# A change to a kernel

A Trainium2 kernel in Tile. Each change is traced through the code before it is run; then its result is given, and at the end why.

## The inputs

From the reference program:

~~~python
D_MODEL = 2048
BATCH = 1
SEQ = 256
DEPTH = 2
HEAD_DIM = 64
SGU_WIDTH = D_MODEL // 2
N_SGU_HEADS = SGU_WIDTH // HEAD_DIM
SGU_HEAD_DIM = SGU_WIDTH // N_SGU_HEADS
CHUNK = 128
ATTN_WIDTH = D_MODEL - SGU_WIDTH
N_Q_HEADS = ATTN_WIDTH // HEAD_DIM
N_KV_HEADS = 4
GROUP = N_Q_HEADS // N_KV_HEADS
WINDOW = 128
BLOCK = 128
NUM_BUCKETS = 32
MAX_DISTANCE = 128
IN_WIDTH = 2 * SGU_WIDTH + N_Q_HEADS * HEAD_DIM + 2 * N_KV_HEADS * HEAD_DIM
D_FF = -(-8 * D_MODEL // (3 * 256)) * 256
EPS = 1e-6
NEG_INF = -1e30
kernel_name = "hybrid_sgu_swa_sink_trunk"
_drawn_inputs = setup_inputs
def setup_inputs(seed: int = 0) -> dict:
    key = jax.random.key(seed)
    ks = jax.random.split(key, 20)
    f32 = jnp.float32
    nrm = lambda k, shape, sc: jax.random.normal(k, shape, f32) * sc
    gain = lambda k, shape: 1.0 + 0.02 * jax.random.normal(k, shape, f32)
    return {
        "x": jax.random.normal(ks[0], (BATCH, SEQ, D_MODEL), f32),
        "rel_bias": nrm(ks[1], (NUM_BUCKETS, N_Q_HEADS), 0.1),
        "norm1_g": gain(ks[2], (DEPTH, D_MODEL)),
        "w_in": nrm(ks[3], (DEPTH, D_MODEL, IN_WIDTH), D_MODEL ** -0.5),
        "sgu_norm_g": gain(ks[4], (DEPTH, N_SGU_HEADS, SGU_HEAD_DIM)),
        "sgu_w": nrm(ks[5], (DEPTH, N_SGU_HEADS, CHUNK, CHUNK), CHUNK ** -0.5),
        "sgu_b": gain(ks[6], (DEPTH, N_SGU_HEADS, CHUNK)),
        "q_norm_g": gain(ks[7], (DEPTH, HEAD_DIM)),
        "k_norm_g": gain(ks[8], (DEPTH, HEAD_DIM)),
        "sinks": nrm(ks[9], (DEPTH, N_Q_HEADS), 0.5),
        "out_norm_a": gain(ks[10], (DEPTH, SGU_WIDTH)),
        "out_norm_b": gain(ks[11], (DEPTH, ATTN_WIDTH)),
        "w_out": nrm(ks[12], (DEPTH, D_MODEL, D_MODEL), D_MODEL ** -0.5),
        "norm2_g": gain(ks[13], (DEPTH, D_MODEL)),
        "w_gate": nrm(ks[14], (DEPTH, D_MODEL, D_FF), D_MODEL ** -0.5),
        "w_up": nrm(ks[15], (DEPTH, D_MODEL, D_FF), D_MODEL ** -0.5),
        "w_down": nrm(ks[16], (DEPTH, D_FF, D_MODEL), D_FF ** -0.5),
    }
def setup_inputs(seed=0):
    import zlib
    import numpy as np
    out = dict(_drawn_inputs(seed))
    spreads = {}
    factors = {'sgu_norm_g': 7.437,
     'sgu_b': 4.959,
     'q_norm_g': 4.72,
     'k_norm_g': 4.646,
     'out_norm_a': 3.962,
     'out_norm_b': 3.755,
     'norm2_g': 3.852,
     'sinks': 5.55}
    for name, (base, spread) in spreads.items():
        noise = np.random.default_rng([zlib.crc32(name.encode()), seed]).standard_normal(out[name].shape)
        drawn = base * np.exp(spread * noise) if base else spread * noise
        out[name] = __import__('jax').numpy.asarray(drawn.astype(out[name].dtype))
    for name, factor in factors.items():
        out[name] = (out[name] * factor).astype(out[name].dtype)
    return out
~~~

## The kernel

This version passes the check below.

~~~python
import itertools
import math
from contextlib import ExitStack
import numpy as np
import concourse.bass as bass
import concourse.tile as tile
from concourse import mybir
from concourse.masks import make_identity
from concourse._compat import with_exitstack
F32 = mybir.dt.float32
F32R = mybir.dt.float32r
BF16 = mybir.dt.bfloat16
AF = mybir.ActivationFunctionType
ALU = mybir.AluOpType
AX = mybir.AxisListType
PSUM = bass.MemoryType.PSUM
P = 128
D = 2048
SEQ = 256
NTOK = SEQ // P
L = 2
HD = 64
NH = 16
NKV = 4
GRP = NH // NKV
WIN = 128
NBUCKET = 32
MAXDIST = 128
SW = 1024
DFF = 5632
NB = 512
KT = D // P
EPS = 1e-6
NEG = -1e30
NI = 3584 // NB
NFF = DFF // NB
ND = D // NB
S_BLOCKS = (1, 2, 3, 4, 5, 6, 7, 8, 9, 10)
GU_BLOCKS = tuple(b for b in range(NFF) if b not in S_BLOCKS)
CHUNK = (2, 3)
ACT_TILES = 8
HALVES = 30 * len(S_BLOCKS)
STD_UNITS = 8 * NFF + 16 * len(GU_BLOCKS)
TAIL = 16
WARM = 12
UNIT_AT = (7, 10, 13, 16, 20, 24)
KV_NORM = (13, 0)
Q_STEPS = 30
Q_FROM = 6
Q_UNITS = (18, 24)
Q1_AT = 6
SPATIAL_AT = ((5, 8), (6, 9))
U_AT = (((3, 6), (2, 3)), ((2, 6), (2, 3)))
END_AT = (((22, 26), (30, 32)), ((26, 28), (30, 32)))
C_G1 = 0
C_G2 = C_G1 + KT
C_GA = C_G2 + KT
C_GB = C_GA + KT // 2
C_SB = C_GB + KT // 2
C_SK = C_SB + NH
C_QG = C_SK + NH
C_KG = C_QG + 1
C_L = C_KG + 1
@with_exitstack
def trunk(ctx, tc, x, xt, w_in, w_q, w_out, w_gate, w_up, w_down, sgu_w, sgu_g, consts,
          band, out):
    nc = tc.nc
    cp = ctx.enter_context(tc.tile_pool(name="cp", bufs=1))
    wp = ctx.enter_context(tc.tile_pool(name="wp", bufs=1))
    tp = ctx.enter_context(tc.tile_pool(name="tp", bufs=8))
    zp = ctx.enter_context(tc.tile_pool(name="zp", bufs=8))
    ap = ctx.enter_context(tc.tile_pool(name="ap", bufs=2))
    sp = ctx.enter_context(tc.tile_pool(name="sp", bufs=4))
    pa = ctx.enter_context(tc.tile_pool(name="pa", bufs=5, space=PSUM))
    pd = ctx.enter_context(tc.tile_pool(name="pd", bufs=2, space=PSUM))
    pm = ctx.enter_context(tc.tile_pool(name="pm", bufs=1, space=PSUM))
    def f(t):
        return t.bitcast(F32)
    def raw_load(src, parts=1):
        raw = wp.tile([P, 2, NB], F32, tag="raw", name="raw", bufs=7)
        n = 2 // parts
        for i in range(parts):
            nc.sync.dma_start(raw[:, i * n : (i + 1) * n, :], src[:, i * n : (i + 1) * n, :])
        return raw
    def split2(raw):
        wh = wp.tile([P, 2, NB], F32R, tag="wh", name="wh", bufs=5)
        wl = wp.tile([P, 2, NB], F32R, tag="wl", name="wl", bufs=4)
        step = 2 if clock[0] > 1 else 1
        for j in range(0, 2, step):
            src = raw[:, j : j + step, :]
            nc.scalar.copy(wh[:, j : j + step, :], src)
            nc.vector.tensor_tensor(
                wl[:, j : j + step, :], src, f(wh[:, j : j + step, :]), ALU.subtract
            )
        return wh, wl
    clock = [0]
    serial = itertools.count()
    pending = []
    def later(delay, fn):
        pending.append((clock[0] + delay, next(serial), fn))
    def tick(w=1.0):
        clock[0] += w
        due = sorted((e for e in pending if e[0] <= clock[0]), key=lambda e: e[:2])
        pending[:] = [e for e in pending if e[0] > clock[0]]
        for e in due:
            e[2]()
    def new_acc(pool=pa, tag="acc"):
        return [pool.tile([P, NB], F32, tag=tag, name=f"{tag}{t}") for t in range(NTOK)]
    turns = itertools.count()
    solo = [False]
    def small_ps(shape, name):
        if solo[0]:
            return pm.tile(shape, F32, tag="sm", name=name)
        pool, tag = ((pm, "sm"), (pd, "dacc"), (pd, "dacc"), (pa, "acc"))[next(turns) % 4]
        return pool.tile(shape, F32, tag=tag, name=name)
    def mm3(acc, ah, al, wh, wl, first, last, again=False):
        nc.tensor.matmul(acc, ah, wh, start=first, stop=False, skip_group_check=again)
        nc.tensor.matmul(acc, ah, wl, start=False, stop=False, skip_group_check=again)
        nc.tensor.matmul(acc, al, wh, start=False, stop=last, skip_group_check=again)
    def unit(src, acts, acc, first, last, again=False):
        raw = raw_load(src, 2 if clock[0] < 4 else 1)
        wh, wl = split2(raw)
        for j in range(2):
            act, aj = acts[j]
            for t in range(NTOK):
                ts = slice(t * P, (t + 1) * P)
                mm3(
                    acc[t], act[:, 0, aj, ts], act[:, 1, aj, ts], wh[:, j, :], wl[:, j, :],
                    first and j == 0, last and j == 1, again,
                )
        tick()
    def product(srcs, pairs):
        acc = new_acc(pd, "dacc") if solo[0] else new_acc()
        n = len(srcs)
        for i, src in enumerate(srcs):
            unit(src, [(pairs[i], 0), (pairs[i], 1)], acc, i == 0, i == n - 1)
            yield
        return acc
    def run(steps, each=lambda: None):
        while True:
            try:
                next(steps)
            except StopIteration as e:
                return e.value
            each()
    cst = cp.tile([P, L, C_L], F32, tag="cst", name="cst")
    nc.sync.dma_start(cst, consts)
    junk = zp.tile([P, NB], BF16, tag="z", name="junk")
    nc.vector.memset(junk, 1.0)
    heat = small_ps([P, NB], "heat")
    for i in range(WARM):
        nc.tensor.matmul(heat, junk[:, :P], junk, start=i == 0, stop=i == WARM - 1)
    mhalf = cp.tile([P, 16], F32, tag="mhalf", name="mhalf")
    nc.vector.memset(mhalf, -0.5)
    tab = cp.tile([P, 16], F32, tag="tab", name="tab")
    nc.scalar.copy(tab, mhalf)
    ident = cp.tile([P, P], F32, tag="ident", name="ident")
    make_identity(nc, ident)
    def small(shape, name):
        return sp.tile(shape, F32, tag=name, name=name)
    anchor = [None]
    def inv_rms(ss, n, width):
        ms = small([P, n], f"ms{n}")
        nc.vector.tensor_scalar(ms, ss, 1.0 / width, EPS, ALU.mult, ALU.add)
        r = small([P, n], f"ir{n}")
        anchor[0] = nc.gpsimd.tensor_tensor(r, ms, mhalf[:, :n], ALU.pow)
        return r
    def split_gain(ps, lay, col, tag):
        pair = tp.tile([P, 2, 2, SEQ], F32R, tag=tag, name=tag)
        for j in range(2):
            g = cst[:, lay, col + j : col + j + 1]
            nc.scalar.activation(pair[:, 0, j, :], ps[:, j, :], AF.Copy, scale=g)
            nc.vector.scalar_tensor_tensor(
                pair[:, 1, j, :], ps[:, j, :], g, f(pair[:, 0, j, :]), ALU.mult, ALU.subtract
            )
        return pair
    def transpose_pair(blocks, ps=None):
        ps = small_ps([P, 2, SEQ], "ps_t") if ps is None else ps
        for j in range(2):
            for t in range(NTOK):
                nc.tensor.transpose(
                    ps[:, j, t * P : (t + 1) * P], blocks[t][:, j * P : (j + 1) * P], ident
                )
        return ps
    def sum_sq(dst, src):
        void = zp.tile([P, NB], BF16, tag="z", name="void")
        nc.scalar.activation(void[:, : src.free_size()], src, AF.Square, accum_out=dst)
    def finish_rms(ss, width):
        tot = small([P, NTOK], "tot")
        nc.vector.tensor_reduce(tot, ss, AX.X, ALU.add)
        r = inv_rms(tot, NTOK, width)
        return [r[:, t : t + 1] for t in range(NTOK)]
    def head_inv(zs, n, then):
        sqs = []
        for z in zs:
            sq = zp.tile([P, NB], F32, tag="z", name="sq")
            nc.scalar.activation(sq[:, : n * HD], z, AF.Square)
            sqs.append(sq)
        def power():
            ss = small([P, NTOK * n], f"hs{n}")
            for t, sq in enumerate(sqs):
                nc.vector.tensor_reduce(
                    ss[:, t * n : (t + 1) * n],
                    sq[:, : n * HD].rearrange("p (h d) -> p h d", d=HD), AX.X, ALU.add,
                )
            r = inv_rms(ss, NTOK * n, HD)
            later(1.5, lambda: then([r[:, t * n : (t + 1) * n] for t in range(NTOK)]))
        later(1, power)
    def bc(a, n):
        return a.unsqueeze(2).to_broadcast([P, a.shape[1], n])
    xres = cp.tile([P, NTOK, D], F32, tag="xres", name="xres")
    pairs1 = []
    ss1 = small([P, NTOK, ND], "ss4")
    def gained(ps, lay, col):
        g = zp.tile([P, 2, SEQ], F32, tag="z", name="g")
        for j in range(2):
            nc.scalar.activation(
                g[:, j, :], ps[:, j, :], AF.Copy, scale=cst[:, lay, col + j : col + j + 1]
            )
        return g
    def extend(g, pool, tag):
        q = g.rearrange("p j (t c) -> p (j t) c", t=NTOK)
        e = zp.tile([P, 4, P], F32, tag="z", name="e")
        nc.vector.tensor_tensor(
            e[:, 0:2, :], q[:, 0::3, :], q[:, 1:2, :].to_broadcast([P, 2, P]), ALU.subtract
        )
        nc.vector.scalar_tensor_tensor(
            e[:, 2, :], e[:, 0, :], -1.0, q[:, 3, :], ALU.mult, ALU.subtract
        )
        nc.vector.scalar_tensor_tensor(
            e[:, 3, :], e[:, 2, :], -1.0, q[:, 2, :], ALU.mult, ALU.subtract
        )
        x = pool.tile([P, 2, 4, P], F32R, tag=tag, name="ext", bufs=8)
        nc.scalar.copy(x[:, 0], e)
        nc.vector.tensor_tensor(x[:, 1], e, f(x[:, 0]), ALU.subtract)
        return x
    def combine(ps, lay, col, ext):
        g = gained(ps, lay, col)
        pair = tp.tile([P, 2, 2, SEQ], F32R, tag="hT", name="hT")
        nc.scalar.copy(pair[:, 0], g)
        nc.vector.tensor_tensor(pair[:, 1], g, f(pair[:, 0]), ALU.subtract)
        ext.append(extend(g, ap, "big"))
        return pair
    def seven(src, pairs, ext, out, end=lambda sg: None):
        bank = [pa.tile([P, NB], F32, tag="acc", name=f"m{i}") for i in range(5)]
        def s_unit(raw, m, i, op, first, last):
            wh, wl = split2(raw)
            for j in range(2):
                ah, al = (op(2 * i + j, h) for h in range(2))
                mm3(
                    bank[m], ah, al, wh[:, j, :], wl[:, j, :], first and j == 0,
                    last and j == 1, m in (0, 2),
                )
            tick(0.5)
        def a_op(k, t):
            return lambda p, h: pairs[p][:, h, k, t * P : (t + 1) * P]
        def e_op(n):
            return lambda p, h: ext[p][:, h, n, :]
        kept = []
        for i in range(4):
            b11 = raw_load(src(0, 0, i))
            b12 = raw_load(src(0, 1, i))
            b22 = raw_load(src(1, 1, i))
            t2 = ap.tile([P, 2, NB], F32, tag="spt", name="t2", bufs=4)
            first, last = i == 0, i == 3
            s_unit(b11, 0, i, a_op(0, 0), first, last)
            yield
            nc.vector.tensor_tensor(b11, b11, b12, ALU.add)
            nc.vector.tensor_tensor(t2, b11, b22, ALU.add)
            s_unit(b11, 1, i, e_op(1), first, last)
            yield
            nc.vector.tensor_tensor(b12, b12, b22, ALU.add)
            s_unit(t2, 3, i, e_op(2), first, last)
            nc.gpsimd.dma_start(t2, src(1, 0, i), accum_op=ALU.add)
            yield
            s_unit(b22, 4, i, e_op(3), first, last)
            yield
            s_unit(b12, 2, i, e_op(0), first, last)
            yield
            kept.append(t2)
        m0, c12, c21, c22 = (
            zp.tile([P, NB], F32, tag="z", name=v) for v in ("m0", "c12", "c21", "c22")
        )
        nc.scalar.copy(m0, bank[0])
        nc.vector.tensor_tensor(m0, bank[3], m0, ALU.add)
        yield
        def add(out, x, y):
            nc.vector.tensor_tensor(out, x, y, ALU.add)
        steps = {
            0: lambda: add(c21, bank[2], m0),
            1: lambda: (nc.scalar.copy(bank[2], c21), add(c12, bank[1], m0)),
            2: lambda: (add(c22, bank[1], c21), add(c12, bank[4], c12)),
            5: lambda: out(0, bank[0], m0, c12),
        }
        for i in range(8):
            if i < 4:
                s_unit(raw_load(src(1, 0, i)), 0, i, a_op(1, 0), False, i == 3)
            else:
                s_unit(kept[i - 4], 2, i - 4, a_op(1, 1), False, i == 7)
            yield
            steps.get(i, lambda: None)()
        later(1, lambda: out(1, bank[2], c21, c22))
        end([m0, c21])
        yield
    def q_product(lay, pairs, ext):
        q = {"k": 0}
        q["steps"] = seven(
            lambda r, c, i: w_q[lay, c, i, r], pairs, ext, lambda *a: q["out"](*a)
        )
        return q
    def q_to(q, share):
        while q["k"] < min(share, 1) * Q_STEPS:
            solo[0] = True
            next(q["steps"])
            q["k"] += 1
            solo[0] = q["k"] < Q_STEPS
    ext1 = []
    def first_pair(p, pairs=pairs1, ext=ext1):
        xr = zp.tile([P, 2, SEQ], F32, tag="z", name="xr")
        nc.sync.dma_start(xr, xt[:, 2 * p : 2 * p + 2, :])
        pairs.append(split_gain(xr, 0, C_G1 + 2 * p, "hT"))
        later(1.5, lambda: ext.append(extend(gained(xr, 0, C_G1 + 2 * p), tp, "aT")))
    def load_x(t, h, ss=ss1):
        c = slice(h * D // 2, (h + 1) * D // 2)
        nc.sync.dma_start(xres[:, t, c], x[t * P : (t + 1) * P, c])
        for n in range(2 * h, 2 * h + 2):
            sum_sq(ss[:, t, n : n + 1], xres[:, t, n * NB : (n + 1) * NB])
    for p in range(2):
        first_pair(p)
    for p in range(2, KT // 2):
        later(p - 1, lambda p=p: first_pair(p))
    for i in range(2 * NTOK):
        later(8 + 3 * i, lambda i=i: load_x(i // 2, i % 2))
    now_q = q_product(0, pairs1, ext1)
    for lay in range(L):
        layer = {}
        def begin(lay=lay, layer=layer, ss1=ss1):
            layer["rstd1"] = finish_rms(ss1, D)
            nsink = small([P, NH], "nsink")
            nc.vector.tensor_scalar(nsink, cst[:, lay, C_SK : C_SK + NH], -1.0, None, ALU.mult)
            layer["nsink"] = nsink
            nr = small([P, NTOK], "nr")
            layer["nrstd1"] = [nr[:, t : t + 1] for t in range(NTOK)]
            for t in range(NTOK):
                nc.vector.tensor_scalar(
                    layer["nrstd1"][t], layer["rstd1"][t], -1.0, None, ALU.mult
                )
        zkv = []
        kT = zp.tile([P, 2, SEQ], F32, tag="z", name="kT")
        def kv_norm(acc, lay=lay, layer=layer, zkv=zkv, kT=kT):
            kd = []
            zz = ap.tile([P, NTOK, NB], F32, tag="big", name="zkv", bufs=8)
            for t in range(NTOK):
                zkv.append(zz[:, t])
                if lay > 0:
                    nc.scalar.activation(zz[:, t], acc[t], AF.Copy, scale=layer["rstd1"][t])
                else:
                    nc.scalar.copy(zz[:, t], acc[t])
            def scaled(inv):
                for t in range(NTOK):
                    k = zp.tile([P, NKV, HD], F32, tag="z", name="k")
                    kin = zkv[t][:, : NKV * HD].rearrange("p (h d) -> p h d", d=HD)
                    nc.vector.tensor_tensor(k, kin, bc(inv[t], HD), ALU.mult)
                    kd.append(k.rearrange("p h d -> p (h d)"))
            def to_T():
                ps = transpose_pair(kd)
                nc.scalar.activation(kT, ps, AF.Copy, scale=cst[:, lay, C_KG : C_KG + 1])
            def norm():
                if lay == 0:
                    for t in range(NTOK):
                        nc.scalar.mul(zkv[t], zkv[t], layer["rstd1"][t])
                head_inv([z[:, : NKV * HD] for z in zkv], NKV, scaled)
                later(5, to_T)
            later(KV_NORM[lay], norm)
        qT = [
            ap.tile([P, 4, SEQ], F32, tag="big", name=f"qT{b}", bufs=8) for b in range(2)
        ]
        qz = ([], [])
        def q_out(t, psum, z, c, layer=layer, qz=qz):
            nc.scalar.activation(z, psum, AF.Copy, scale=layer["rstd1"][t])
            qz[0].append(z)
            qz[1].append(c)
        def q_norm(b, lay=lay, layer=layer, qT=qT, qz=qz):
            qn = qz[b]
            if b == 1:
                for t in range(NTOK):
                    nc.scalar.mul(qn[t], qn[t], layer["nrstd1"][t])
            def scaled(inv):
                for t in range(NTOK):
                    z3 = qn[t].rearrange("p (h d) -> p h d", d=HD)
                    nc.vector.tensor_tensor(z3, z3, bc(inv[t], HD), ALU.mult)
            head_inv(qn, 8, scaled)
            def to_T(c):
                ps = transpose_pair([qn[t][:, 2 * c * P : (2 * c + 2) * P] for t in range(NTOK)])
                nc.scalar.activation(
                    qT[b][:, 2 * c : 2 * c + 2, :], ps, AF.Copy,
                    scale=cst[:, lay, C_QG : C_QG + 1],
                )
            for c in range(2):
                later(3 + 2 * c, lambda c=c: to_T(c))
        ssb = small([P, NTOK, 2], "ssb")
        ob = {}
        bias = {}
        pairs_b = [None] * NKV
        def load_bias(g, bias=bias):
            bt = ap.tile([P, GRP, SEQ], F32, tag="big", name="bias", bufs=8)
            nc.gpsimd.dma_start(bt, band[g])
            bias[g] = bt
        def attend(gp, t, i0, n, zkv=zkv, kT=kT, qT=qT, ob=ob, bias=bias, layer=layer):
            nk = (t + 1) * P
            nh = 2 * n
            isl = slice(i0, i0 + n)
            nsink = layer["nsink"].rearrange("p (g i) -> p g i", i=GRP)[:, 2 * gp : 2 * gp + 2, isl]
            s = ap.tile([P, 2, n, nk], F32, tag="spt", name="s", bufs=4)
            ps = [small_ps([P, n, nk], f"ps_s{r}") for r in range(2)]
            for i in range(n):
                for r in range(2):
                    rows = slice(HD * r, HD * r + HD)
                    nc.tensor.matmul(
                        ps[r][:, i, :], qT[gp][rows, i0 + i, t * P : (t + 1) * P], kT[rows, gp, :nk],
                        start=True, stop=True,
                    )
            for r in range(2):
                nc.vector.scalar_tensor_tensor(
                    s[:, r], ps[r], 1.0 / math.sqrt(HD), bias[2 * gp + r][:, isl, SEQ - nk :],
                    ALU.mult, ALU.add,
                )
            def row(name):
                return small([P, 2 * GRP], name)[:, :nh].rearrange("p (r i) -> p r i", r=2)
            m, nm, es, den, rden = (row(v) for v in ("m", "nm", "es", "den", "rden"))
            nc.vector.tensor_reduce(m, s, AX.X, ALU.max)
            nc.vector.scalar_tensor_tensor(nm, m, -1.0, nsink, ALU.mult, ALU.min)
            nc.vector.tensor_tensor(es, nm, nsink, ALU.subtract)
            def exps():
                for r in range(2):
                    for i in range(n):
                        nc.scalar.activation(
                            s[:, r, i], s[:, r, i], AF.Exp, bias=nm[:, r, i : i + 1],
                            accum_out=den[:, r, i : i + 1],
                        )
                nc.scalar.activation(es, es, AF.Exp)
            s8 = s.rearrange("p r i (b k) -> p (r i b) k", k=P)
            pts = []
            def turn():
                pt = ap.tile([P, 8, P], F32, tag="spt", name="pt", bufs=4)
                pts.append(pt)
                for half in range(2):
                    pst = small_ps([P, 4, P], "ps_p")
                    for i in range(4):
                        nc.tensor.transpose(pst[:, i, :], s8[:, 4 * half + i, :], ident)
                    nc.scalar.copy(pt[:, 4 * half : 4 * half + 4], pst)
            def weigh():
                pt = pts[0]
                nc.vector.tensor_tensor(rden, den, es, ALU.add)
                nc.vector.reciprocal(rden, rden)
                pv = small_ps([P, 2, n, HD], "ps_v")
                for r in range(2):
                    cols = slice((NKV + 2 * gp + r) * HD, (NKV + 2 * gp + r + 1) * HD)
                    for i in range(n):
                        for b in range(t + 1):
                            nc.tensor.matmul(
                                pv[:, r, i], pt[:, (r * n + i) * (t + 1) + b, :], zkv[b][:, cols],
                                start=b == 0, stop=b == t,
                            )
                if (gp, t) not in ob:
                    ob[gp, t] = zp.tile([P, NB], F32, tag="z", name="ob")
                o4 = ob[gp, t].rearrange("p (r i d) -> p r i d", r=2, d=HD)[:, :, isl]
                nc.vector.tensor_tensor(
                    o4, pv, rden.unsqueeze(3).to_broadcast([P, 2, n, HD]), ALU.mult
                )
            later(1, exps)
            later(2.95, turn)
            later(5, weigh)
        def attend_end(gp, r, lay=lay, ob=ob, ssb=ssb, pairs_b=pairs_b):
            if r == 0:
                for t in range(NTOK):
                    sum_sq(ssb[:, t, gp : gp + 1], ob[gp, t])
            g = 2 * gp + r
            ps = transpose_pair([ob[gp, t][:, r * 2 * P : (r + 1) * 2 * P] for t in range(NTOK)])
            pairs_b[g] = split_gain(ps, lay, C_GB + 2 * g, "aT")
        gate = {}
        def v_gate(b, acc, lay=lay, layer=layer, gate=gate):
            wm = ap.tile([P, 8, P], F32, tag="big", name="wm", bufs=8)
            with tc.issue_after(layer["anchor"].ins):
                nc.gpsimd.dma_start(wm, sgu_w[lay, :, 8 * b : 8 * b + 8, :])
            nc.gpsimd.affine_select(
                out=wm, in_=wm, pattern=[[0, 8], [1, P]], compare_op=ALU.is_ge, fill=0.0,
                base=0, channel_multiplier=-1,
            )
            gb = zp.tile([P, NB], F32, tag="z", name="gb")
            nc.gpsimd.dma_start(gb, sgu_g[lay, b * NB : (b + 1) * NB].partition_broadcast(P))
            v = ap.tile([P, NTOK, NB], F32, tag="big", name="v", bufs=8)
            vh = v.rearrange("p c (h d) -> p h c d", d=HD)
            gate[b] = v
            def spatial(half):
                hs = slice(4 * half, 4 * half + 4)
                ps = small_ps([P, 4, NTOK, HD], "ps_g")
                for h in range(4):
                    nc.tensor.matmul(
                        ps[:, h], wm[:, 4 * half + h, :], vh[:, 4 * half + h],
                        start=True, stop=True,
                    )
                sb = cst[:, lay, C_SB + 8 * b + 4 * half : C_SB + 8 * b + 4 * half + 4]
                for t in range(NTOK):
                    nc.vector.tensor_tensor(vh[:, hs, t], ps[:, :, t], bc(sb, HD), ALU.add)
            for t in range(NTOK):
                nc.scalar.activation(v[:, t], acc[t], AF.Gelu, scale=layer["rstd1"][t])
            def scaled(inv):
                for t in range(NTOK):
                    v3 = v[:, t].rearrange("p (h d) -> p h d", d=HD)
                    nc.vector.tensor_tensor(v3, v3, bc(inv[t], HD), ALU.mult)
                    nc.vector.tensor_tensor(v[:, t], v[:, t], gb, ALU.mult)
            head_inv([v[:, t] for t in range(NTOK)], 8, scaled)
            for half in range(2):
                later(SPATIAL_AT[lay][half], lambda half=half: spatial(half))
        ssa = small([P, NTOK, 2], "ssa")
        pairs_a = []
        def u_gated(b, acc, lay=lay, layer=layer, gate=gate, ssa=ssa, pairs_a=pairs_a):
            us = []
            for t in range(NTOK):
                u = zp.tile([P, NB], F32, tag="z", name="u")
                nc.scalar.activation(u, acc[t], AF.Gelu, scale=layer["rstd1"][t])
                us.append(u)
            def gated():
                for t, u in enumerate(us):
                    nc.vector.tensor_tensor(u, u, gate[b][:, t], ALU.mult)
            def squares():
                for t, u in enumerate(us):
                    sum_sq(ssa[:, t, b : b + 1], u)
            later(1, gated)
            later(2, squares)
            def to_T(c):
                ps = transpose_pair([us[t][:, 2 * c * P : (2 * c + 2) * P] for t in range(NTOK)])
                pairs_a.append(split_gain(ps, lay, C_GA + 4 * b + 2 * c, "aT"))
            for c in range(2):
                later(U_AT[lay][b][c], lambda c=c: to_T(c))
        def norm_block(n, ss, pairs, lay, col, ext=None):
            def to_T(c):
                lo = n * NB + 2 * c * P
                ps = pm.tile([P, 2, SEQ], F32, tag="sm", name="ps_n")
                transpose_pair([xres[:, t, lo : lo + 2 * P] for t in range(NTOK)], ps)
                at = col + 4 * n + 2 * c
                pairs.append(
                    split_gain(ps, lay, at, "hT") if ext is None else combine(ps, lay, at, ext)
                )
            for c in range(2):
                later(2 + c, lambda c=c: to_T(c))
            for t in range(NTOK):
                sum_sq(ss[:, t, n : n + 1], xres[:, t, n * NB : (n + 1) * NB])
        def block(nb, lay=lay, pairs=pairs1):
            return product([w_in[lay, nb, c] for c in range(KT // 2)], pairs)
        now_q["out"] = q_out
        count = [ND * 2 if lay > 0 else -Q_FROM]
        def with_q(q=now_q, count=count, lay=lay):
            count[0] += 1
            if count[0] > 0:
                q_to(q, count[0] / Q_UNITS[lay])
        later(1 if lay > 0 else 21, begin)
        kv_norm(run(block(4), with_q))
        acc = run(block(2), with_q)
        layer["anchor"] = anchor[0]
        v_gate(0, acc)
        if lay == 0:
            v_gate(1, run(block(3), with_q))
        later(1, lambda q_norm=q_norm: q_norm(0))
        later(Q1_AT, lambda q_norm=q_norm: q_norm(1))
        for g in range(2):
            load_bias(g)
        units = [(gp, t, i0, n) for gp in range(2) for t, i0, n in ((0, 0, GRP), (1, 0, 2), (1, 2, 2))]
        for i, (gp, t, i0, n) in enumerate(units):
            at = UNIT_AT[i]
            later(at, lambda gp=gp, t=t, i0=i0, n=n, attend=attend: attend(gp, t, i0, n))
            if i == 2:
                for g in range(2, NKV):
                    later(at, lambda g=g, load_bias=load_bias: load_bias(g))
        for gp in range(2):
            for r in range(2):
                later(END_AT[lay][gp][r], lambda gp=gp, r=r, attend_end=attend_end: attend_end(gp, r))
        rstds = {}
        def finish_mixed(kind, ss, rstds=rstds):
            rstds[kind] = finish_rms(ss, SW)
        later(END_AT[lay][1][0] + 1, lambda ssb=ssb, finish_mixed=finish_mixed: finish_mixed("b", ssb))
        if lay > 0:
            v_gate(1, run(block(3)))
        for b in range(2):
            u_gated(b, run(block(b)))
        later(3, lambda ssa=ssa, finish_mixed=finish_mixed: finish_mixed("a", ssa))
        ss2 = small([P, NTOK, ND], "ss4")
        pairs2 = []
        ext2 = []
        def part(kind, n, rstds=rstds):
            pairs, base = (pairs_b, NKV) if kind == "b" else (pairs_a, 0)
            acc = new_acc()
            for c in range(NKV):
                unit(w_out[lay, n, base + c], [(pairs[c], 0), (pairs[c], 1)], acc, c == 0, c == NKV - 1)
                yield
            for t in range(NTOK):
                xs = xres[:, t, n * NB : (n + 1) * NB]
                nc.vector.scalar_tensor_tensor(
                    xs, acc[t], rstds[kind][t], xs, ALU.mult, ALU.add
                )
        early = [part("a", n) for n in range(2)]
        for p in early:
            next(p)
            next(p)
        for p in early:
            run(p)
        for n in range(2, ND):
            run(part("a", n))
        for n in range(ND):
            run(part("b", n))
            norm_block(n, ss2, pairs2, lay, C_G2, ext2)
        rstd2 = finish_rms(ss2, D)
        nr = small([P, NTOK], "nr")
        nrstd2 = [nr[:, t : t + 1] for t in range(NTOK)]
        def negate(rstd2=rstd2, nrstd2=nrstd2):
            for t in range(NTOK):
                nc.vector.tensor_scalar(nrstd2[t], rstd2[t], -1.0, None, ALU.mult)
        later(2, negate)
        ss1 = small([P, NTOK, ND], "ss4")
        pairs1 = []
        ext1 = []
        final_out = lay == L - 1
        pairs_f = {}
        def act_T(b, c, sg, pairs_f=pairs_f):
            ps = pm.tile([P, 2, SEQ], F32, tag="sm", name="ps_f")
            transpose_pair([sg[t][:, 2 * c * P : (2 * c + 2) * P] for t in range(NTOK)], ps)
            pair = tp.tile([P, 2, 2, SEQ], F32R, tag="aT", name="aT")
            nc.scalar.copy(pair[:, 0], ps)
            nc.vector.tensor_tensor(pair[:, 1], ps, f(pair[:, 0]), ALU.subtract)
            pairs_f.setdefault(b, []).append(pair)
        held = []
        live = [0]
        def release(live=live, held=held, act_T=act_T):
            while held and live[0] < ACT_TILES:
                live[0] += 1
                act_T(*held.pop(0))
        def act_later(b, sg, held=held, release=release):
            for c in range(2):
                def ready(c=c):
                    held.append((b, c, sg))
                    release()
                later(2 + c, ready)
        def gated(t, psum, sg, c, rstd2=rstd2, nrstd2=nrstd2):
            nc.scalar.activation(sg, psum, AF.Silu, scale=rstd2[t])
            nc.vector.scalar_tensor_tensor(sg, c, nrstd2[t], sg, ALU.mult, ALU.mult)
        def s_block(b, lay=lay, pairs2=pairs2, ext2=ext2, gated=gated, act_later=act_later):
            return seven(
                lambda r, c, i: (w_gate, w_up)[c][lay, b, i, r], pairs2, ext2, gated,
                lambda sg: act_later(b, sg),
            )
        seven_done = [False]
        def s_stream(s_block=s_block):
            for b in S_BLOCKS:
                yield from s_block(b)
        seeds = []
        left = [NFF]
        def even(b, w, lay=lay, pairs2=pairs2):
            acc = new_acc(pd, "dacc")
            for i in range(4):
                for q in range(2):
                    acts = [(pairs2[2 * i + j], q) for j in range(2)]
                    unit(w[lay, b, i, q], acts, acc, i == 0 and q == 0, i == 3 and q == 1)
                    yield True
            return acc
        def gate_up(b, even=even, act_later=act_later, seeds=seeds, left=left):
            acc = yield from even(b, w_gate)
            sg = []
            for t in range(NTOK):
                s = zp.tile([P, NB], F32, tag="z", name="sg")
                nc.scalar.activation(s, acc[t], AF.Silu, scale=rstd2[t])
                sg.append(s)
            acc = yield from even(b, w_up)
            for t in range(NTOK):
                nc.vector.scalar_tensor_tensor(
                    sg[t], acc[t], rstd2[t], sg[t], ALU.mult, ALU.mult
                )
                later(1.5 + 0.5 * t, lambda t=t: left[0] < NFF or seeds[0](0, t))
            act_later(b, sg)
        accs = {}
        full = {}
        def seed(n, t, accs=accs, final_out=final_out, seven_done=seven_done):
            if (n, t) not in accs:
                on_pa = seven_done[0] and (final_out or n == 1)
                pool, tag = (pa, "acc") if on_pa else (pd, "dacc")
                accs[n, t] = pool.tile([P, NB], F32, tag=tag, name=f"{tag}{t}")
                nc.scalar.copy(accs[n, t], xres[:, t, n * NB : (n + 1) * NB])
        seeds.append(seed)
        def flush(t, full=full):
            if t in full:
                full.pop(t)()
        def turn_over(t, token, nxt, full=full, flush=flush, seed=seed):
            if full.get(t) is token:
                flush(t)
                if nxt is not None:
                    seed(nxt, t)
        def down(blocks, lay=lay, pairs_f=pairs_f, norm_block=norm_block, ss1=ss1, pairs1=pairs1, ext1=ext1, left=left, live=live, release=release, accs=accs, full=full, seed=seed, flush=flush, turn_over=turn_over):
            left[0] -= len(blocks)
            final = left[0] == 0
            last = final and lay == L - 1
            def out_of(n, t, acc):
                parts = 2 if last and n == ND - 1 else 1
                w = NB // parts
                for i in range(parts):
                    cs = slice(n * NB + i * w, n * NB + (i + 1) * w)
                    xs = xres[:, t, cs]
                    nc.scalar.copy(xs, acc[:, i * w : (i + 1) * w])
                    if last:
                        nc.sync.dma_start(out[t * P : (t + 1) * P, cs], xs)
                if t == NTOK - 1 and final and lay < L - 1:
                    norm_block(n, ss1, pairs1, lay + 1, C_G1, ext1)
            for n in range(ND):
                for t in range(NTOK):
                    if seven_done[0] and (last or n == 1):
                        seed(n, t)
                        flush(t)
                    else:
                        flush(t)
                        seed(n, t)
                if seven_done[0] and n < (ND - 1 if last else 2):
                    for t in range(NTOK):
                        seed(n + 1, t)
                acc = [accs.pop((n, t)) for t in range(NTOK)]
                for k, b in enumerate(blocks):
                    for c in range(2):
                        pair = pairs_f[b][c]
                        unit(
                            w_down[lay, b, n, c], [(pair, 0), (pair, 1)], acc,
                            False, k == len(blocks) - 1 and c == 1, True,
                        )
                        if n == ND - 1:
                            live[0] -= 1
                            release()
                        yield True
                end = final and n == ND - 1
                for t in range(NTOK):
                    token = lambda n=n, t=t, acc=acc: out_of(n, t, acc[t])
                    full[t] = token
                    if end:
                        flush(t)
                    else:
                        nxt = (n + 1) % ND
                        later(1 + 0.5 * t, lambda t=t, token=token, nxt=nxt: turn_over(t, token, nxt))
        def std_stream(gate_up=gate_up, down=down, pairs_f=pairs_f, left=left):
            gus = list(GU_BLOCKS)
            downed = set()
            while left[0]:
                full = [b for b in sorted(pairs_f) if len(pairs_f[b]) == 2 and b not in downed]
                rest = left[0] == len(full)
                if len(full) >= (CHUNK[0] if downed else 1) or rest:
                    blocks = full[: CHUNK[1]]
                    downed.update(blocks)
                    yield from down(blocks)
                elif gus:
                    yield from gate_up(gus.pop(0))
                else:
                    yield False
        other = std_stream()
        done = 0
        for k, _ in enumerate(s_stream()):
            while done * HALVES < (k + 1) * (STD_UNITS - TAIL) and next(other, False):
                done += 1
        seven_done[0] = True
        if lay < L - 1:
            now_q = q_product(lay + 1, pairs1, ext1)
        done = -2 * ND
        for went in other:
            if not went:
                tick()
                continue
            done += 1
            if lay < L - 1 and done > 0:
                q_to(now_q, done / Q_UNITS[1])
def _bucket(dist):
    n = np.maximum(dist, 0)
    exact = NBUCKET // 2
    nf = np.maximum(n, 1).astype(np.float32)
    large = exact + (
        np.log(nf / np.float32(exact)) / np.float32(math.log(MAXDIST / exact))
        * np.float32(NBUCKET - exact)
    ).astype(np.int32)
    return np.where(n < exact, n, np.minimum(large, NBUCKET - 1))
def _blocks(w):
    l, k, n = w.shape
    return np.ascontiguousarray(
        w.reshape(l, k // (2 * P), 2, P, n // NB, NB).transpose(0, 4, 1, 3, 2, 5)
    )
def _parities(w):
    l, k, n = w.shape
    return w.reshape(l, k // (4 * P), 2, 2, P, n // NB, NB).transpose(0, 5, 1, 3, 4, 2, 6)
def _cols(g):
    return g.reshape(-1, P).T
def kernel(**inputs):
    import concourse.bacc as bacc
    from concourse.bass_utils import run_bass_kernel_spmd
    a = {k: np.asarray(v) for k, v in inputs.items()}
    x = a["x"].reshape(SEQ, D)
    xt = x.T.reshape(KT, P, SEQ).transpose(1, 0, 2)
    consts = np.concatenate(
        [
            np.concatenate(
                [
                    _cols(a["norm1_g"][l]),
                    _cols(a["norm2_g"][l]),
                    _cols(a["out_norm_a"][l]),
                    _cols(a["out_norm_b"][l]),
                    a["sgu_b"][l].T,
                    np.broadcast_to(a["sinks"][l], (P, NH)),
                    np.concatenate([a["q_norm_g"][l]] * 2)[:, None],
                    np.concatenate([a["k_norm_g"][l]] * 2)[:, None],
                ],
                axis=1,
            )[:, None]
            for l in range(L)
        ],
        axis=1,
    )
    dist = np.arange(P)[:, None] + P - np.arange(SEQ)[None]
    valid = (dist >= 0) & (dist < WIN)
    band = np.where(valid[..., None], a["rel_bias"][_bucket(dist)], np.float32(NEG))
    band = band.transpose(2, 0, 1).reshape(NKV, GRP, P, SEQ).transpose(0, 2, 1, 3)
    q0, q1 = 2 * SW, 2 * SW + NH * HD
    wq = a["w_in"][:, :, q0:q1].reshape(L, D, 2, 2, GRP, HD).transpose(0, 1, 2, 4, 3, 5)
    w_in = np.concatenate([a["w_in"][:, :, :q0], a["w_in"][:, :, q1:]], axis=2)
    down = a["w_down"].reshape(L, NFF, 2, 2, P, ND, NB).transpose(0, 1, 5, 2, 4, 3, 6)
    arrays = {
        "x": x,
        "xt": xt,
        "w_in": _blocks(w_in),
        "w_q": _parities(wq.reshape(L, D, NH * HD)),
        "w_out": _blocks(a["w_out"]),
        "w_gate": _parities(a["w_gate"]),
        "w_up": _parities(a["w_up"]),
        "w_down": down,
        "sgu_w": a["sgu_w"].transpose(0, 3, 1, 2),
        "sgu_g": a["sgu_norm_g"].reshape(L, SW),
        "consts": consts,
        "band": band,
    }
    arrays = {f"in_{k}_dram": np.ascontiguousarray(v) for k, v in arrays.items()}
    nc = bacc.Bacc("TRN2", target_bir_lowering=False, num_devices=1, dynamic_dma_scratch_size=4096)
    args = [
        nc.dram_tensor(k, v.shape, mybir.dt.from_np(v.dtype), kind="ExternalInput").ap()
        for k, v in arrays.items()
    ]
    args.append(nc.dram_tensor("out_0_dram", (SEQ, D), F32, kind="ExternalOutput").ap())
    with tile.TileContext(nc) as tc:
        trunk(tc, *args)
    r = run_bass_kernel_spmd(nc, [arrays], core_ids=[0])
    return r.results[0]["out_0_dram"].reshape(1, SEQ, D)
~~~

## The check

Each version is built for the chip and then run in the instruction-level simulator with its race detector on. The run must end, and the outputs must be finite and agree with the reference within bounds. A version can fail by a data race, a semaphore race, a deadlock, NaN or inf, wrong values, a read of memory that it has not written, or a refusal by the build. The simulator fills memory that was never written with NaN and refuses most reads of bytes that still belong to an earlier tile. Tile gives a tile its slot at its first write; tiles of one tag take their slots in the order in which the code first writes them, while other ready work may be reordered; a deadlock over slots is found when the kernel is built.

## Change 1, to the kernel above

~~~diff
--- before.py
+++ after.py
@@ -43,15 +43,19 @@
 STD_UNITS = 8 * NFF + 16 * len(GU_BLOCKS)
 TAIL = 16
 WARM = 12
-UNIT_AT = (7, 10, 13, 16, 20, 24)
+UNIT_AT = (8, 11, 14, 17, 21, 25)
 KV_NORM = (13, 0)
 Q_STEPS = 30
-Q_FROM = 6
-Q_UNITS = (18, 24)
+Q_FROM = 8
+Q_UNITS = (16, 24)
 Q1_AT = 6
-SPATIAL_AT = ((5, 8), (6, 9))
-U_AT = (((3, 6), (2, 3)), ((2, 6), (2, 3)))
-END_AT = (((22, 26), (30, 32)), ((26, 28), (30, 32)))
+Q_T = (((4, 6), (6, 9)), ((4, 6), (4, 7)))
+SPATIAL_AT = (((5, 8), (6, 9)), ((6, 9), (7, 10)))
+U_AT = (((2, 5), (2, 3)), ((3, 7), (2, 3)))
+END_AT = (((23, 27), (31, 33)), ((22, 27), (31, 33)))
+FF_FIRST = 3
+EXT_AT = 5
+GATE_LOAD = ((14, 23), (5, 15))
 C_G1 = 0
 C_G2 = C_G1 + KT
 C_GA = C_G2 + KT
@@ -315,11 +319,17 @@
             q["k"] += 1
             solo[0] = q["k"] < Q_STEPS
     ext1 = []
+    xrs = [None]
     def first_pair(p, pairs=pairs1, ext=ext1):
-        xr = zp.tile([P, 2, SEQ], F32, tag="z", name="xr")
-        nc.sync.dma_start(xr, xt[:, 2 * p : 2 * p + 2, :])
+        if p % 2 == 0:
+            xrs[0] = ap.tile([P, 4, SEQ], F32, tag="big", name="xr", bufs=8)
+            if p > 0:
+                nc.sync.dma_start(xrs[0], xt[:, 2 * p : 2 * p + 4, :])
+        xr = xrs[0][:, 2 * (p % 2) : 2 * (p % 2) + 2, :]
+        if p < 2:
+            nc.sync.dma_start(xr, xt[:, 2 * p : 2 * p + 2, :])
         pairs.append(split_gain(xr, 0, C_G1 + 2 * p, "hT"))
-        later(1.5, lambda: ext.append(extend(gained(xr, 0, C_G1 + 2 * p), tp, "aT")))
+        later(EXT_AT + 0.5 * p, lambda: ext.append(extend(gained(xr, 0, C_G1 + 2 * p), tp, "aT")))
     def load_x(t, h, ss=ss1):
         c = slice(h * D // 2, (h + 1) * D // 2)
         nc.sync.dma_start(xres[:, t, c], x[t * P : (t + 1) * P, c])
@@ -397,7 +407,7 @@
                     scale=cst[:, lay, C_QG : C_QG + 1],
                 )
             for c in range(2):
-                later(3 + 2 * c, lambda c=c: to_T(c))
+                later(Q_T[lay][b][c], lambda c=c: to_T(c))
         ssb = small([P, NTOK, 2], "ssb")
         ob = {}
         bias = {}
@@ -479,9 +489,9 @@
             ps = transpose_pair([ob[gp, t][:, r * 2 * P : (r + 1) * 2 * P] for t in range(NTOK)])
             pairs_b[g] = split_gain(ps, lay, C_GB + 2 * g, "aT")
         gate = {}
-        def v_gate(b, acc, lay=lay, layer=layer, gate=gate):
+        def gate_load(b, lay=lay, layer=layer, gate=gate):
             wm = ap.tile([P, 8, P], F32, tag="big", name="wm", bufs=8)
-            with tc.issue_after(layer["anchor"].ins):
+            with tc.issue_after(anchor[0].ins):
                 nc.gpsimd.dma_start(wm, sgu_w[lay, :, 8 * b : 8 * b + 8, :])
             nc.gpsimd.affine_select(
                 out=wm, in_=wm, pattern=[[0, 8], [1, P]], compare_op=ALU.is_ge, fill=0.0,
@@ -489,6 +499,9 @@
             )
             gb = zp.tile([P, NB], F32, tag="z", name="gb")
             nc.gpsimd.dma_start(gb, sgu_g[lay, b * NB : (b + 1) * NB].partition_broadcast(P))
+            gate[b] = wm, gb
+        def v_gate(b, acc, lay=lay, layer=layer, gate=gate):
+            wm, gb = gate[b]
             v = ap.tile([P, NTOK, NB], F32, tag="big", name="v", bufs=8)
             vh = v.rearrange("p c (h d) -> p h c d", d=HD)
             gate[b] = v
@@ -512,7 +525,7 @@
                     nc.vector.tensor_tensor(v[:, t], v[:, t], gb, ALU.mult)
             head_inv([v[:, t] for t in range(NTOK)], 8, scaled)
             for half in range(2):
-                later(SPATIAL_AT[lay][half], lambda half=half: spatial(half))
+                later(SPATIAL_AT[lay][b][half], lambda half=half: spatial(half))
         ssa = small([P, NTOK, 2], "ssa")
         pairs_a = []
         def u_gated(b, acc, lay=lay, layer=layer, gate=gate, ssa=ssa, pairs_a=pairs_a):
@@ -557,9 +570,9 @@
                 q_to(q, count[0] / Q_UNITS[lay])
         later(1 if lay > 0 else 21, begin)
         kv_norm(run(block(4), with_q))
-        acc = run(block(2), with_q)
-        layer["anchor"] = anchor[0]
-        v_gate(0, acc)
+        later(GATE_LOAD[lay][0], lambda gate_load=gate_load: gate_load(0))
+        later(GATE_LOAD[lay][1], lambda gate_load=gate_load: gate_load(1))
+        v_gate(0, run(block(2), with_q))
         if lay == 0:
             v_gate(1, run(block(3), with_q))
         later(1, lambda q_norm=q_norm: q_norm(0))
@@ -757,8 +770,10 @@
                     yield False
         other = std_stream()
         done = 0
+        while done < FF_FIRST and next(other):
+            done += 1
         for k, _ in enumerate(s_stream()):
-            while done * HALVES < (k + 1) * (STD_UNITS - TAIL) and next(other, False):
+            while done < FF_FIRST + (k + 1) * (STD_UNITS - TAIL - FF_FIRST) / HALVES and next(other, False):
                 done += 1
         seven_done[0] = True
         if lay < L - 1:
~~~

### Trace

1. Hunks in order.
 - Constants: `UNIT_AT`, `SPATIAL_AT` (now indexed by layer, b, half), `U_AT` and `END_AT` move; `Q_FROM` goes 6 to 8 and `Q_UNITS[0]` 18 to 16; `Q_T`, `FF_FIRST`, `EXT_AT`, `GATE_LOAD` are new.
 - `first_pair`: `xr` leaves tag "z" of `zp` for tag "big" of `ap`, shape [128, 4, 256], one tile for two pairs. The extension is delayed to `EXT_AT + 0.5 * p`.
 - `q_norm`: transpose delays come from `Q_T`.
 - `gate_load` is split out of `v_gate`; `gate[b]` first holds `(wm, gb)`, and the anchor becomes `anchor[0]`.
 - `spatial` is indexed by `b` as well.
 - The two gate loads are queued after `kv_norm`.
 - The feed-forward interleave starts `FF_FIRST` steps early.

2. `xr` indices. For p = 0 the tile is made and chunks 0:2 go to rows 0:2; for p = 1 chunks 2:4 go to rows 2:4. For p = 2 one DMA brings `xt[:, 4:8]`, and p = 3 reads rows 2:4, which are chunks 6:8. For p = 6 it is `xt[:, 12:16]`, which ends at `KT` = 16. Each `later` lambda captures its own local `xr`, so a later replacement of `xrs[0]` does not reach it. 4 × 256 × 4 = 4096 bytes equals the other "big" tiles, so the tag does not grow.

3. Are extensions ready, and in order, when the q product indexes `ext[p]`? Queue times are 5 and 5.5 for p = 0, 1; then (p − 1) + 5 + 0.5p, which is 7, 8.5, 10, 11.5, 13 and 14.5. The list fills in order. The first q step comes after the ninth unit, at clock 9, and its second step reads `ext[0]` and `ext[1]`. Group i = 1 reads `ext[2]`, `ext[3]` after clock 15. No index is missing.

4. Does `gate[b]` exist before `v_gate` unpacks it? `block(4)` ends at clock 8, so the loads are due at 22 and 31. `block(2)` adds 8 units and 15 q steps of 0.5, ending at 23.5; `block(3)` adds 8 and 13 × 0.5, ending at 38. Both loads precede their use. `begin` is due at 21 and sets `anchor[0]` in `inv_rms`, so `anchor[0].ins` is not taken from `None`.

5. `Q_FROM` reaches `count = [ND * 2 if lay > 0 else -Q_FROM]`. For layer 0 the count starts at −8. `product` yields once per unit, 8 times for `KT // 2`, and `run` calls `each()` after every yield. After `block(4)` the count is exactly 0, and `if count[0] > 0` has never been true. Thus `q_to` has not run, and `solo[0]` is still `False`.

6. Which PSUM pool does `block(2)` then use? Its generator runs `acc = new_acc(pd, "dacc") if solo[0] else new_acc()` at its first `next`, with `solo[0]` false. It takes two tiles of tag "acc" in `pa`. Under the old value −6 the count became 1 after the seventh unit of `block(4)`, so `solo[0]` was already true here and the choice was `pd`. The pool has therefore changed for this block.

7. Slots of `pa`: `bufs=5`, each a 2 KiB bank; the Trainium skill (PSUM) gives 8 banks per partition, and 5 + 2 + 1 fills them. `block(4)`'s two accumulators free after `nc.scalar.copy(zz[:, t], acc[t])`. Unit 1 of `block(2)` then first-writes its two, leaving 3 free. They stay held until the Gelu in `v_gate(0, run(block(2), with_q))`, after unit 8.

8. Q steps by hand: `q_to` runs while k < count × 30/16 = 1.875 × count.
 - count 1: steps 1, 2 write `bank[0]`, `bank[1]`; "acc" holds 4.
 - count 2: limit 3.75, steps 3, 4. Step 3 writes `bank[3]`, the fifth slot. Step 4 writes `bank[4]`, a sixth: no slot.
 - count 3: steps 5, 6. Step 5 needs `bank[2]`, a seventh; step 6 goes to `bank[0]`.
 - count 4: steps 7, 8 go to `bank[1]` and `bank[3]`.
 - count 5: limit 9.375, steps 9, 10 go to `bank[4]` and `bank[2]` again.
 Neither of `bank[4]` and `bank[2]` can be placed before `block(2)`'s accumulators are released.

9. Could reordering finish `block(2)` first? Its units 3, 4 and 5 own accumulator slots already, so their matmuls may go ahead of step 4's. They also need `wh` and `wl` from `split2`: `wh` has `bufs=5`, `wl` has `bufs=4`, each first-written in code order. Step 4's `split2` needs no PSUM, so it takes a `wl` that only its own blocked `mm3` can free. Steps 5, 9 and 10 do the same. After step 10, four `wl` tiles are waiting on unplaced banks.

10. Unit 6 of `block(2)` comes next in code and needs a fifth `wl`, which must be first-written after those four. None can free. The cycle: `bank[4]` waits for `block(2)`'s accumulators; these wait for the Gelu; the Gelu needs units 6, 7 and 8; unit 6 waits for `wl`; `wl` waits for the matmuls into `bank[4]` and `bank[2]`. Does any schedule give `bank[4]` a slot earlier? `bank[0]`, `bank[1]` and `bank[3]` are read only near the end of `seven`, and `block(2)`'s writes precede them in tag order. None does.

11. Remaining places. `FF_FIRST` runs three `even` units first in `pd`; `next(other)` yields `True` there, and `(k + 1) * (STD_UNITS - TAIL - FF_FIRST) / HALVES` is only a new ratio. `Q_T`, `U_AT` and `END_AT` change delays only; their effect on "big", "aT" and "z" orders comes later in the program than step 10. `wm` and `gb` are fully written by DMA before `spatial` and `scaled` read them. In layer 1 the count starts at 8, so the first-block threshold does not recur.

12. Weighing: the slot cycle of steps 6 to 10 holds for every order that respects first-write order within a tag, and it appears in layer 0 while the schedule is made. No operand or index fault was found ahead of it. The forecast is a deadlock over slots, reported when the kernel is built.

Verdict before the run: it deadlocks (chance of passing: 4 in 100).

### Result

The version deadlocked.

~~~text
DeadlockException: Deadlock detected!
Tile m4_390 (needed by I-479, InstMatmult from kernel.py::121) is waiting for a slot of tag 'acc' of pool 'pa' (bufs=5); all of that tag's slots are held by acc0_356, acc1_357, m0_386, m1_387, m3_389.
Tile wh_665 (needed by I-667, InstTensorCopy from kernel.py::95) is waiting for a slot of tag 'wh' (without tag= or offset=, a tile's tag is its name) of pool 'wp' (bufs=5); all of that tag's slots are held by wh_475, wh_513, wh_620, wh_630, wh_642.
Tile wl_643 (needed by I-645, InstTensorTensor from kernel.py::96) is waiting for a slot of tag 'wl' (without tag= or offset=, a tile's tag is its name) of pool 'wp' (bufs=4); all of that tag's slots are held by wl_476, wl_514, wl_621, wl_631.
Tile raw_822 (needed by I-823, InstDMACopy from kernel.py::87) is waiting for a slot of tag 'raw' (without tag= or offset=, a tile's tag is its name) of pool 'wp' (bufs=7); all of that tag's slots are held by raw_640, raw_658, raw_660, raw_662, raw_687, raw_756, raw_797.
If the tiles on a line above must be live at the same time, raise bufs= for their tag or give some of them another tag.
  line 862, in kernel: with tile.TileContext(nc) as tc:
~~~

## Trying a fix

Steps 5 to 10 found it: `Q_FROM = 8` leaves `solo[0]` false, so `block(2)` holds `acc0_356` and `acc1_357` in `pa`. With `m0_386`, `m1_387` and `m3_389` they fill the 5 slots; `m4_390` waits. `block(2)` must select `pd`; setting the flag first keeps `Q_FROM` and `Q_UNITS`.

~~~diff
--- before.py
+++ after.py
@@ -573,4 +573,5 @@
         later(GATE_LOAD[lay][0], lambda gate_load=gate_load: gate_load(0))
         later(GATE_LOAD[lay][1], lambda gate_load=gate_load: gate_load(1))
+        solo[0] = True
         v_gate(0, run(block(2), with_q))
         if lay == 0:
~~~

`block(2)` now takes the two free `dacc` slots, and `pa` serves the five banks once the `zz` copies release `block(4)`. No `small_ps` call falls between the assignment and the first q step, and step 30 clears the flag. In layer 1 it is already true. The remaining risk is a hidden slot cycle in "z" or "big": at the second gate's squares, four q tiles, `kT`, `gb` and two `sq` make exactly eight. Chance of passing: 82 in 100.

The patched version passed the check.

The run confirms that the changed version builds and passes with `block(2)` on "dacc"; it was not run on a chip. The patch cures the fault and keeps every constant of the change, giving up only `block(2)`'s slots in `pa`. `Q_FROM = 7` is another way to make `block(2)` select `pd`, untested, since the count then reaches 1 within `block(4)`.

## Why change 1 failed

`product` chooses its pool at its first `next`, and `solo[0]` becomes true only as a side effect of `q_to`. The rule that decides the case is the check's: slots of a tag are taken in code order, so a blocked tile also blocks later ones. `Q_FROM = 6` protected the old lines: the seventh unit of `block(4)` already ran q steps, before `block(2)` began.

On a chip. The build stops while the instructions are being ordered, so no program exists and nothing reaches a chip.

The trace in hindsight. The forecast was right. Steps 5 and 6 decided it, with the count of exactly 0 after `block(4)` and the pool chosen from `solo[0]`; steps 8 to 10 hold too, and the message bears out the first unplaced tile and the four held `wl` tiles.

Step 11 put off the effect of the new delays on the orders of "aT", "big" and "z". The failing build left that open. The patched version keeps all those delays and the early load of `gb`, and it passes, so for this check they bring no further slot cycle and no race.

To carry over. When a start count is changed, check every pool choice that reads a flag set as a side effect of that start: find its value when the generator first runs, then count the tag's live tiles against `bufs`. Where they exceed it, see whether the release of a slot needs work that is itself held up behind the waiting tile.
